# A change to a kernel

A Trainium2 kernel in raw Bass. Each change is traced through the code before it is run; then its result is given, and at the end why.

## The inputs

From the reference program:

~~~python
D_MODEL = 1024
BATCH = 1
SEQ = 256
DEPTH = 2
N_MIXERS = 2
N_CONV_LAYERS = (DEPTH + 1) // 2
N_POOL_LAYERS = DEPTH // 2
CONV_WIDTH = 3
POOL_WINDOWS = (2, 4, 8, 16)
N_POOL_GROUPS = len(POOL_WINDOWS)
POOL_GROUP_W = D_MODEL // N_POOL_GROUPS
N_KEYS = 128
N_EXPERTS = N_KEYS * N_KEYS
PEER_HEADS = 8
PEER_TOPK = 16
D_QUERY = 256
D_HALF = D_QUERY // 2
TOK_CHUNK = 128
N_MOD = 6
EPS = 1e-6
kernel_name = "hybrid_shortconv_pool_peer_adaln"
_drawn_inputs = setup_inputs
def setup_inputs(seed: int = 0) -> dict:
    key = jax.random.key(seed)
    ks = jax.random.split(key, 20)
    D = D_MODEL
    nrm = lambda k, shape, s: jax.random.normal(k, shape, jnp.float32) * s
    inv = D ** -0.5
    return {
        "x": nrm(ks[0], (BATCH, SEQ, D), 1.0),
        "c": nrm(ks[1], (BATCH, D), 1.0),
        "norm1_g": 1.0 + nrm(ks[2], (DEPTH, D), 0.05),
        "norm2_g": 1.0 + nrm(ks[3], (DEPTH, D), 0.05),
        "w_mod": nrm(ks[4], (DEPTH, D, N_MOD * D), 0.5 * inv),
        "b_mod": nrm(ks[5], (DEPTH, N_MOD * D), 0.02),
        "conv_w_in": nrm(ks[6], (N_CONV_LAYERS, D, 3 * D), inv),
        "conv_w": nrm(ks[7], (N_CONV_LAYERS, CONV_WIDTH, D), CONV_WIDTH ** -0.5),
        "conv_w_out": nrm(ks[8], (N_CONV_LAYERS, D, D), inv),
        "pool_w_in": nrm(ks[9], (N_POOL_LAYERS, D, D), inv),
        "pool_w_grp": nrm(ks[10], (N_POOL_LAYERS, N_POOL_GROUPS, POOL_GROUP_W, POOL_GROUP_W), POOL_GROUP_W ** -0.5),
        "pool_scale": 1.0 + nrm(ks[11], (N_POOL_LAYERS, D), 0.1),
        "pool_w_out": nrm(ks[12], (N_POOL_LAYERS, D, D), inv),
        "peer_w_q": nrm(ks[13], (DEPTH, D, PEER_HEADS * D_QUERY), inv),
        "peer_k1": nrm(ks[14], (DEPTH, N_KEYS, D_HALF), D_HALF ** -0.5),
        "peer_k2": nrm(ks[15], (DEPTH, N_KEYS, D_HALF), D_HALF ** -0.5),
        "peer_u": nrm(ks[16], (DEPTH, N_EXPERTS, D), inv),
        "peer_v": nrm(ks[17], (DEPTH, N_EXPERTS, D), 0.5),
        "final_g": 1.0 + nrm(ks[18], (D,), 0.05),
    }
def setup_inputs(seed=0):
    import zlib
    import numpy as np
    out = dict(_drawn_inputs(seed))
    spreads = {}
    factors = {}
    for name, (base, spread) in spreads.items():
        noise = np.random.default_rng([zlib.crc32(name.encode()), seed]).standard_normal(out[name].shape)
        drawn = base * np.exp(spread * noise) if base else spread * noise
        out[name] = __import__('jax').numpy.asarray(drawn.astype(out[name].dtype))
    for name, factor in factors.items():
        out[name] = (out[name] * factor).astype(out[name].dtype)
    return out
~~~

## The kernel

This version passes the check below. Parts that the changes do not touch are left out, as marked.

~~~python
from contextlib import ExitStack
import concourse.bass as bass
from concourse import mybir
F32 = mybir.dt.float32
F32R = mybir.dt.float32r
BF16 = mybir.dt.bfloat16
U32 = mybir.dt.uint32
ALU = mybir.AluOpType
ACT = mybir.ActivationFunctionType
AX_X = mybir.AxisListType.X
P = 128
D = 1024
DC = D // P
T = 256
TC = T // P
LAYERS = 2
NEXT = 5
MODS = 6
HEADS = 8
KEYS = 128
TOPK = 16
HALF = KEYS // 2
EPS = 1e-6
RING = 4
AHEAD = 3
WINDOWS = (16, 8, 4, 2)
PAD = max(WINDOWS)
TAPS = 3
SET = 8
SETS = P // SET
# ... lines 31 to 37 stand in the diff
LATE_S = LATE_T * WAYS // P
LATE_K = TOPK // WAYS
LATE_GROUPS = HALF // 2
TURN = 76
FIRST_SET = 80
BANKS = 4
FOLDS = BANKS + KEYS - FIRST_SET
PARTS = 3
CHUNK = 1024
CHUNKS = KEYS * P // CHUNK
WRING = 4
WTILES = 2
GROUPS = KEYS // WTILES
LOWEST = -3.0e38
C_C, C_N1, C_N2 = 0, 8, 24
C_BM = 40
C_CW = C_BM + LAYERS * MODS * DC
C_PS = C_CW + TAPS * DC
C_FG = C_PS + DC
C_IOTA = C_FG + DC
C_EYE = C_IOTA + P
C_CNT = C_EYE + P
SMALL = C_CNT + len(WINDOWS) * PAD
HEAD = [(1, 0, 1), (1, 1, 1), (1, 2, 2), (1, 4, 2), (1, 6, 2), (0, 0, 2), (0, 2, 2), (0, 4, 2), (0, 6, 1), (0, 7, 1)]
STREAM = [[("conv_in", 24), ("conv_out", 8), ("query", 16), ("up", KEYS), ("down", KEYS)],
          [("pool_in", 8), ("pool_group", 4), ("pool_out", 8), ("query", 16), ("up", KEYS), ("down", KEYS)]]
def places():
    at, n = {}, 0
    for layer, runs in enumerate(STREAM):
        for name, tiles in runs:
            at[layer, name] = n
            n += tiles
    return at, n
class Steps:
    def __init__(self, eng, sem):
        self.eng, self.sem, self.n = eng, sem, 0
    def did(self, ins):
        ins.then_inc(self.sem, 1)
        self.n += 1
        return self.n
    def need(self, value):
        self.eng.wait_ge(self.sem, value)
    def link(self, ins):
        self.need(self.did(ins))
def program(nc, small, x_in, k_t, w_mod, conv_in, conv_out, query, up, down, pool_in, pool_group, pool_out,
            x_spill, out):
    AT, TILES = places()
    tiles_of = {("conv_in", 0): conv_in, ("conv_out", 0): conv_out, ("pool_in", 1): pool_in,
                ("pool_group", 1): pool_group, ("pool_out", 1): pool_out}
    for layer in range(LAYERS):
        for name, src in (("query", query), ("up", up), ("down", down)):
            tiles_of[name, layer] = src[layer]
    with ExitStack() as ctx:
        def sb(name, shape, dt):
            return ctx.enter_context(nc.sbuf_tensor(name, shape, dt))
        def sem(name):
            return ctx.enter_context(nc.semaphore(name))
        A = sb("acts", [P, KEYS * T], F32)
        raw = sb("raw", [P, RING, D], F32)
        high = [sb(f"high{s}", [P, DC, P], F32R) for s in range(RING)]
        low = [sb(f"low{s}", [P, DC, P], F32R) for s in range(RING)]
        mov = sb("mov", [P, DC, 2, T], F32R)
# ... lines 100 to 116 left out
        wt = [added[:]] + [mov_h[:, RING + n].bitcast(F32) for n in range(WRING - 1)]
        table = [nc.dram_tensor(f"table{n}", (P * KEYS * P, 1), F32, kind="Internal").ap() for n in range(LAYERS)]
        rows = [v.rearrange("(p n) one -> p (n one)", p=P) for v in table]
        table2 = [nc.dram_tensor(f"late{n}", (P * KEYS * LATE_T, 1), F32, kind="Internal").ap() for n in range(LAYERS)]
        rows2 = [v.rearrange("(p n) one -> p (n one)", p=P) for v in table2]
        shelf = [nc.dram_tensor(f"shelf{n}", (LATE_S, P, 2 * P // WAYS), F32, kind="Internal").ap() for n in range(LAYERS)]
        wt2 = [mov_l[:, RING + n, 0:WTILES * LATE_T].bitcast(F32) for n in range(WRING)]
# ... lines 124 to 158 left out
        ROWS = TC * HEADS
        E = part(B0, TC * D).rearrange("p (tc n) -> p tc n", tc=TC)
        B1 = TURN * T
        Q = part(B1, 2 * HEADS * T).rearrange("p (n t) -> p n t", n=2 * HEADS)
        S = part(B1 + 4096, ROWS * 2 * KEYS)
        EQ = part(B1 + 8192, 2 * 2 * TOPK * TOPK)
# ... lines 165 to 170 left out
        AB = part(o + 1024, 4 * TOPK).bitcast(U32)
        EX = part(o + 1088, 2 * T)
        GT1 = part(o + 1600, P)
        PLACE = part(o + 1600 + P, TOPK)
# ... lines 175 to 179 left out
        v16 = part(o + 1888, 4 * TOPK).rearrange("p (r s n) -> p r s n", r=2, s=2)
        s3 = part(o + 1952, 4 * KEYS).rearrange("p (r s n) -> p r s n", r=2, s=2)
        cand = part(o + 2464, 2 * TOPK * TOPK).rearrange("p (r n) -> p r n", r=2)
        cand2 = part(o + 2976, 2 * TOPK * TOPK).rearrange("p (r n) -> p r n", r=2)
# ... lines 184 to 191 left out
        product = sem("product")
# ... lines 193 to 220 left out
        picked, landed, weighed = sem("picked"), sem("landed"), sem("weighed")
        zeroed = [sem(f"zeroed{n}") for n in range(LAYERS)]
        wt_in = [sem(f"wt_in{n}") for n in range(WRING)]
        packed, shelved, fetched = sem("packed"), sem("shelved"), sem("fetched")
        zeroed2 = [sem(f"zeroed2_{n}") for n in range(LAYERS)]
        late_in = [sem(f"late_in{n}") for n in range(LATE_S)]
        wt2_in = [sem(f"wt2_in{n}") for n in range(WRING)]
# ... lines 228 to 241 left out
        GROUP = range(AT[1, "pool_group"], AT[1, "pool_group"] + 4)
        def tile_row(s):
            return raw[:, s]
        def taken_of(n, v):
            return v[:, 0:D // 2] if isinstance(n, int) and n in GROUP else v
# ... lines 247 to 255 left out
        def _(sp):
            sp.sem_inc(mtile_used, 2)
            sp.sem_inc(next_used, NEXT)
            sp.dma_start(sm[:], small).then_inc(small_in, 16)
            def load(layer, name, j, s):
                n0 = AT[layer, name]
                static = isinstance(j, int)
                if not static or n0 + j >= RING:
                    sp.wait_ge(low_ready, j + (n0 - RING + 1))
                src = tiles_of[name, layer]
                src = src[j] if static else src[bass.ds(j, 1)].rearrange("a p n -> (a p) n")
                sp.dma_start(tile_row(s), src).then_inc(raw_full[s], 16)
            def load_mod(layer, m, k, t, slot):
                sp.wait_ge(mtile_used, t + 1)
                sp.dma_start(mtile[:, slot], w_mod[layer, k * P:(k + 1) * P, m * D:(m + 1) * D]
                             ).then_inc(mtile_in[slot], 16)
            for n, (m, k, ks) in enumerate(HEAD):
                if n == 2:
                    sp.dma_start(A[:, 0:DC * T], x_in).then_inc(x_in_s, 16)
                if n == len(HEAD) - 2:
                    load(0, "conv_in", 0, 0)
                sp.dma_start(mhead[:, m, k:k + ks],
# ... lines 278 to 282 left out
            for t in range(1, 32):
                if t < 24:
                    load(0, "conv_in", t, t % RING)
                elif t < 32:
                    load(0, "conv_out", t - 24, t % RING)
                for u in range(2 * DC):
                    if behind[u] == t:
                        load_mod(0, *mods[u], u, u % 2)
                if t in shift2:
                    n = shift2[t]
                    sp.wait_ge(macc_done, 1)
                    if n >= 2:
                        sp.wait_ge(shift2_in[n % 2], (n // 2) * 16)
                    sp.dma_start(mhead[:, 1, n], w_mod[0, n * P:(n + 1) * P, 3 * D:4 * D]
                                 ).then_inc(shift2_in[n % 2], 16)
            def run(layer, name, tiles, first=0):
                with sp.Fori(0, tiles // RING) as i:
                    for s in range(RING):
                        load(layer, name, i * RING + (first + s), s)
            def clear(layer, at):
                cols = bass.ds(at, CHUNK) if not isinstance(at, int) else slice(at, at + CHUNK)
                sp.dma_start(rows[layer][:, cols], nothing).then_inc(zeroed[layer], 16)
            def clear_late(layer, n):
                at = HALF * LATE_T + n * CHUNK
                sp.dma_start(rows2[layer][:, at:at + CHUNK], nothing).then_inc(zeroed2[layer], 16)
            sp.wait_ge(const_ready, 5)
            for layer in range(LAYERS):
                if layer == 1:
                    run(1, "pool_in", 8)
                    for q in range(4):
                        sp.wait_ge(low_ready, GROUP[q] - RING + 1)
                        sp.dma_start(raw[:, q, 0:D // 2], pool_group[q][:, 0:D // 2]).then_inc(raw_full[q], 16)
                    run(1, "pool_out", 8)
                for j in range(16):
                    load(layer, "query", j, j % RING)
                    if j % 2:
                        k = j // 2
                        if layer == 0:
                            sp.wait_ge(shift2_used, k + 1)
                        else:
                            sp.wait_ge(z_ready, DC)
                        sp.dma_start(mhead[:, 1, k], w_mod[layer, k * P:(k + 1) * P, 5 * D:6 * D]
                                     ).then_inc(gate2_in[k], 16)
                    elif layer == 0:
                        clear(0, j // 2 * CHUNK)
                if layer == 0:
                    for j in range(8):
                        load(0, "up", j, j % RING)
                        clear(0, (8 + j) * CHUNK)
                    with sp.Fori(0, CHUNKS // 2) as i:
                        for s in range(RING):
                            load(0, "up", i * RING + (8 + s), s)
                            if s % 2:
                                clear(1, i * (2 * CHUNK) + s // 2 * CHUNK)
                    done = 8 + CHUNKS // 2 * RING
                    for n in range(LAYERS * LATE_T * HALF // CHUNK):
                        load(0, "up", done + n, n % RING)
                        clear_late(n % LAYERS, n // LAYERS)
                    done += LAYERS * LATE_T * HALF // CHUNK
                else:
                    done = 0
                run(layer, "up", LATE_UP - done, done)
                sp.wait_ge(shelved, 16 * LATE_S * (layer + 1))
                sp.wait_ge(hot1_ready, layer * LAYER_SETS + LATE_SETS)
                sp.dma_start(spare[0], shelf[layer][0]).then_inc(fetched, 16)
# ... lines 348 to 356 stand in the diff
                if layer == 1:
                    run(1, "down", HALF - RING, HALF + RING)
                else:
                    sp.dma_start(keys, k_t[1]).then_inc(keys_in, 16)
                    for j in range(HALF):
                        if j >= RING:
                            load(0, "down", HALF + j, j % RING)
                        if j % 8 < NEXT:
                            t = j // 8 * NEXT + j % 8
                            m, k = t // DC, t % DC
                            sp.wait_ge(next_used, t + 1)
                            sp.dma_start(ntile[:, j % 8], w_mod[1, k * P:(k + 1) * P, m * D:(m + 1) * D]
                                         ).then_inc(next_in[j % 8], 16)
            for n in range(4):
                sp.wait_ge(xr_done, 4 * DC + 2 * n + 2)
                sp.dma_start(out[:, 2 * n * T:(2 * n + 2) * T],
                             A[:, B0 + 2 * n * T:B0 + (2 * n + 2) * T]).then_inc(stored, 16)
            sp.wait_ge(stored, 4 * 16)
        @block.gpsimd
        def _(pool):
            nc.gpsimd.memset(ones[:], 1.0).then_inc(const_ready, 1)
            nc.gpsimd.memset(eps[:], EPS).then_inc(const_ready, 1)
            nc.gpsimd.memset(zeros[:], 0.0).then_inc(const_ready, 1)
            nc.gpsimd.memset(macc[:, 2:MODS].rearrange("p m n -> p (m n)"), 0.0).then_inc(const_ready, 1)
            nc.gpsimd.memset(nothing, 0.0).then_inc(const_ready, 1)
            def add_gates(layer, p):
                pool.wait_ge(picked, layer * HEADS + p + 1)
                if layer or p:
                    pool.wait_ge(landed, 16 * TOPK * (layer * HEADS + p))
                for k in range(TOPK):
                    col = p * TOPK + k
                    nc.gpsimd.indirect_dma_start(
# ... lines 389 to 401 stand in the diff
                    pool.wait_ge(late_in[m], 16 * LATE_K * (layer * HEADS + h))
                col = h * LATE_K + k
                nc.gpsimd.indirect_dma_start(
                    table2[layer], bass.IndirectOffsetOnAxis(ap=LATE_AT[m][:, col:col + 1], axis=0),
                    LATE_GATE[m][:, col:col + 1], None,
                    compute_op=ALU.add).then_inc(late_in[m], 16)
            def fetch_late(layer, i, s, free):
                if free is not None:
                    pool.wait_ge(weighed2, free)
                n = WTILES * LATE_T
                at = i * (WRING * n) + (HALF * LATE_T + s * n)
                cols = bass.ds(at, n) if not isinstance(at, int) else slice(at, at + n)
                nc.gpsimd.dma_start(wt2[s], rows2[layer][:, cols]).then_inc(wt2_in[s], 16)
            for layer in range(LAYERS):
                pool.wait_ge(zeroed[layer], 16 * CHUNKS)
# ... lines 417 to 439 stand in the diff
                    fetch_late(layer, 0, s, layer * LATE_GROUPS - WRING + s + 1 if layer else None)
                with pool.Fori(0, LATE_GROUPS // WRING - 1) as i:
                    for s in range(WRING):
                        fetch_late(layer, i + 1, s, i * WRING + (layer * LATE_GROUPS + s + 1))
        @block.scalar
        def _(act):
            act.sem_inc(evac_act, 2)
            act.sem_inc(evac_dve, 2)
            def round_tile(n, s):
                act.wait_ge(product, n + 1)
                nc.scalar.activation(taken_of(n, flat(high[s])), taken_of(n, tile_row(s)), ACT.Copy
                                     ).then_inc(high_ready, 1)
            def arrived(k, s):
                act.wait_ge(raw_full[s], k * 16)
            def ahead(i, n0, s):
                t = s + AHEAD
                arrived(i + (n0 // RING + t // RING + 1), t % RING)
                round_tile(i * RING + (n0 + t), t % RING)
            def second_half(i, n, bank_, to):
                act.wait_ge(product, i * RING + (n + 1 + RING))
                nc.scalar.activation(to, bank_[:, T:2 * T], ACT.Copy).then_inc(half_out, 1)
            def load_table(func):
                warm_count[0] += 1
                nc.scalar.activation(warm[:], eps[:], func).then_inc(warmed, 1)
                act.wait_ge(warmed, warm_count[0])
            warm_count = [0]
            def square(c):
                nc.scalar.activation(sq[:, c], X[:, c], ACT.Square).then_inc(sq_done, 1)
            def norm(k):
                if k == 0:
                    act.wait_ge(x_in_s, 16)
                    for c in range(DC):
                        square(c)
                elif k % 2:
                    act.dma_start(x_spill, flat2(X)).then_inc(spilled, 16)
                act.wait_ge(stat_done, k + 1)
                nc.scalar.activation(sd, gp[:, 0, 0:TC], ACT.Sqrt, bias=eps[:, 0:1],
                                     scale=1.0 / D).then_inc(sd_done, 1)
                if k == 4:
                    return
                if k == 0:
                    for n in range(AHEAD):
                        arrived(1, n)
                        nc.scalar.activation(flat(high[n]), tile_row(n), ACT.Copy).then_inc(high_ready, 1)
                shift = mod[:, (3 * (k % 2)) * DC:(3 * (k % 2) + 1) * DC]
                act.wait_ge(mod_taken, 4 * (2, 4, 6, 6)[k])
                for c in range(DC):
                    act.wait_ge(xr_done, DC * k + c + 1)
                    nc.scalar.activation(mov_h[:, c], xr[:, c], ACT.Identity,
                                         bias=shift[:, c:c + 1]).then_inc(mh_done, 1)
            def flat2(v):
                return v.rearrange("p c t -> p (c t)")
            def split_z(free, ready):
                for c in range(DC):
                    act.wait_ge(*free(c))
                    act.wait_ge(*ready(c))
                    nc.scalar.activation(mov_h[:, c], Z[:, c], ACT.Copy).then_inc(mh_done, 1)
            def only_round(n0, tiles):
                with act.Fori(0, tiles // RING) as i:
                    for s in range(RING):
                        ahead(i, n0, s)
            def conv_in_rounds(n0):
                for t in range(3 * DC - 1):
                    ahead(t // RING, n0, t % RING)
                    if t % 3 == 0:
                        act.wait_ge(evac_dve, 2 + t)
                        act.wait_ge(product, n0 + t + 1 + RING)
# ... lines 507 to 521 left out
            for layer in range(LAYERS):
                norm_k = 2 * layer
                norm(norm_k)
                if layer == 0:
                    conv_in_rounds(AT[0, "conv_in"])
                    round_and_square(AT[0, "conv_out"], 24)
                else:
                    n0 = AT[1, "pool_in"]
                    for j in range(8):
                        ahead(j // RING, n0, j % RING)
                        act.wait_ge(product, n0 + j + 1 + RING)
                        nc.scalar.activation(UP[:, j, PAD:PAD + T], ps[:, j % 2, 0:T], ACT.Copy).then_inc(evac_dve, 1)
                    split_z(lambda c: (product, AT[1, "pool_group"] + RING), lambda c: (z_ready, c + 1))
                    n0 = AT[1, "pool_group"]
                    for j in range(4):
                        ahead(0, n0, j)
                        act.wait_ge(product, n0 + j + 1 + RING)
# ... lines 539 to 541 left out
                    round_and_square(AT[1, "pool_out"], 44)
                norm(norm_k + 1)
                n0 = AT[layer, "query"]
                load_table(ACT.Gelu)
                for s in range(RING):
                    ahead(0, n0, s)
                    if s < 2:
                        act.wait_ge(product, n0 + s + 1 + RING)
# ... lines 550 to 553 left out
                with act.Fori(0, 16 // RING - 1) as i:
                    for s in range(RING):
                        ahead(i, n0 + RING, s)
                        second_half(i, n0 + RING + s, ps[:, s % 2],
                                    A[:, bass.ds(i * (RING * T) + (B1 + (RING + s) * T), T)])
                act.wait_ge(evac_act, 2 + layer * (16 + KEYS) + 16)
                act.wait_ge(spilled, 16 * (layer + 1))
                n0 = AT[layer, "up"]
                def gelu(i, first, s):
                    ahead(i, n0 + first, s)
                    act.wait_ge(product, i * RING + (n0 + first + s + 1 + RING))
                    nc.scalar.activation(A[:, bass.ds(i * (RING * T) + (first + s) * T, T)],
                                         ps[:, s % 2, 0:T], ACT.Gelu).then_inc(evac_act, 1)
                def gelus(first, trips):
                    with act.Fori(0, trips) as i:
# ... lines 569 to 577 left out
                exps = {(HEADS + 1) * p + (11 if p else 9): p for p in range(HEADS)}
                for j in range(8, FIRST_SET):
                    if j in exps:
                        p = exps[j]
                        act.wait_ge(soft_in, HEADS * layer + p + 1)
                        sc = SC[:, TC * p * TOPK:TC * (p + 1) * TOPK]
# ... lines 584 to 588 left out
                def place(i, s):
                    return A[:, bass.ds(i * (RING * T) + (FIRST_SET + s) * T, T)]
# ... lines 591 to 597 left out
                for n in range(LATE_S):
                    t = LATE_T // LATE_S
# ... lines 600 to 602 left out
                with act.Fori(0, trips) as i:
# ... lines 604 to 611 left out
                def weight(g, s, group, late=None):
                    act.wait_ge(weighed, group + (layer * GROUPS + 1))
                    if late is not None:
                        act.wait_ge(weighed2, late + (layer * LATE_GROUPS + 1))
                    nc.scalar.activation(mov_h[:, s], A[:, bass.ds(g * T, T)] if not isinstance(g, int)
# ... lines 617 to 630 left out
                n0 = AT[layer, "down"]
                for half in range(2):
                    first = half * HALF
                    act.wait_ge(weighted, layer * LAYER_SETS + (SETS, LAYER_SETS)[half])
                    for s in range(2 if half == 0 else 0, AHEAD):
                        if half == 0:
                            act.wait_ge(block_left, layer * RING + s + 1)
                        else:
                            act.wait_ge(product, n0 + first + s + 1)
                        weight(first + s, s, (first + s) // WTILES, s // WTILES if half else None)
                    with act.Fori(0, HALF // RING - 1) as i:
                        for s in range(RING):
                            ahead(i, n0 + first, s)
                            weight(i * RING + (first + s + AHEAD), (s + AHEAD) % RING,
                                   i * (RING // WTILES) + (first + s + AHEAD) // WTILES,
                                   i * (RING // WTILES) + (s + AHEAD) // WTILES if half else None)
# ... lines 647 to 650 left out
                    weight(first + HALF - 1, RING - 1, (first + HALF - 1) // WTILES,
                           (HALF - 1) // WTILES if half else None)
# ... lines 653 to 674 left out
        def _(dve):
# ... lines 676 to 711 left out
            def finish_mod(layer, m0, m1):
# ... lines 713 to 719 left out
                else:
                    for r in range(4):
                        q = slice(32 * r, 32 * r + 32)
# ... lines 723 to 729 left out
            def norm(k, shift_last=None):
# ... lines 731 to 750 left out
                if k == 2:
                    rest_of(AT[1, "pool_in"] + 1)
# ... lines 753 to 772 left out
                if k == 2:
                    rest_of(AT[1, "pool_in"] + 2)
# ... lines 775 to 786 left out
            def bank(n0, j):
                slot(n0 + j)
                dve.wait_ge(product, n0 + j + 1 + RING)
# ... lines 790 to 798 left out
            def residual(n0, layer):
# ... lines 800 to 806 left out
                for c in range(DC):
# ... lines 808 to 818 left out
                    dve.wait_ge(product, n0 + c + 1 + RING)
# ... lines 820 to 828 left out
            def retrieval(layer, n0):
# ... lines 830 to 836 left out
                def index(p, r, side):
                    a = ((2 * p + r) * 2 + side) * TOPK
                    return IDX[:, a:a + TOPK]
                def best(p, r):
                    a = (2 * p + r) * TOPK
                    return SC[:, a:a + TOPK], FL[:, a:a + TOPK]
                def numbers(p):
                    cols = slice(2 * p * TOPK, 2 * (p + 1) * TOPK)
                    two = SC[:, cols].rearrange("p (r k) -> p r k", r=2)
                    top, total_ = RS[:, 2 * p:2 * p + 2], SUM[:, 2 * p:2 * p + 2]
                    n = 2 * TOPK
                    nc.vector.tensor_scalar(AB[:, 0:n], FL[:, cols], 4, None, ALU.logical_shift_right)
                    split = did(nc.vector.tensor_scalar(AB[:, n:2 * n], FL[:, cols], TOPK - 1, None,
# ... lines 850 to 852 left out
                    eq = EQ.rearrange("p (k n) -> p k n", n=TOPK)
                    same = did(nc.vector.tensor_tensor(
                        eq, AB.unsqueeze(2).broadcast_to([P, 4 * TOPK, TOPK]),
                        iota[:, 0:TOPK, 0].unsqueeze(1).broadcast_to([P, 4 * TOPK, TOPK]), ALU.is_equal))
                    yield
                    need(same)
                    for side in range(2):
                        e = EQ[:, side * 2 * TOPK * TOPK:(side + 1) * 2 * TOPK * TOPK]
                        e = e.rearrange("p (r k n) -> p r k n", r=2, n=TOPK)
                        i = IDX[:, 4 * p * TOPK:4 * (p + 1) * TOPK].rearrange("p (r s n) -> p r s n", r=2, s=2)
                        ins = nc.vector.tensor_tensor(e, e, i[:, :, side].unsqueeze(2)
                                                      .broadcast_to([P, 2, TOPK, TOPK]), ALU.mult)
                    chosen = did(ins)
                    dve.wait_ge(soft_exp, HEADS * layer + p + 1)
# ... lines 867 to 870 left out
                    for side in range(2):
                        ex = EX[:, side * T:(side + 1) * T].rearrange("p (r h k) -> p r h k", r=2, h=HEADS)[:, :, p]
                        e = EQ[:, side * 2 * TOPK * TOPK:(side + 1) * 2 * TOPK * TOPK]
                        ins = nc.vector.tensor_reduce(ex, e.rearrange("p (r k n) -> p r k n", r=2, n=TOPK), AX_X,
# ... lines 875 to 878 left out
                    if layer and p == 0:
                        dve.wait_ge(landed, 16 * TOPK * HEADS)
                    one = slice(p * TOPK, (p + 1) * TOPK)
                    placed = did(nc.vector.scalar_tensor_tensor(PLACE, EX[:, T:2 * T][:, one], float(KEYS),
                                                                EX[:, one], ALU.mult, ALU.add))
                    for r, to in ((0, GT0), (1, GT1)):
                        nc.vector.tensor_tensor(to[:, one], two[:, r], top[:, r:r + 1].broadcast_to([P, TOPK]),
                                                ALU.mult)
                    need(placed)
                    nc.vector.scalar_tensor_tensor(DEST[:, one], PLACE, float(P),
                                                   tok[:].broadcast_to([P, TOPK]),
                                                   ALU.mult, ALU.add).then_inc(picked, 1)
                before = iter(())
                for p in range(DC):
# ... lines 893 to 917 left out
                    m4 = did(nc.vector.tensor_tensor(
                        cand.rearrange("p r (a b) -> p r a b", a=TOPK),
                        v16[:, :, 0].unsqueeze(3).broadcast_to([P, 2, TOPK, TOPK]),
                        v16[:, :, 1].unsqueeze(2).broadcast_to([P, 2, TOPK, TOPK]), ALU.add))
# ... lines 922 to 931 left out
                    top = did(nc.vector.tensor_copy(RS[:, 2 * p:2 * p + 2],
                                                    turn(SC, TOPK)[:, 2 * p:2 * p + 2, 0]))
# ... lines 934 to 951 left out
                    sc = turn(SC, TOPK)[:, 2 * p:2 * p + 2]
                    nc.vector.tensor_tensor(sc, sc, RS[:, 2 * p:2 * p + 2].unsqueeze(2).broadcast_to([P, 2, TOPK]),
# ... lines 954 to 963 left out
                dve.wait_ge(picked, HEADS * (layer + 1))
# ... lines 965 to 986 left out
            def pack():
                t = slice(0, LATE_T)
                def ways(v):
                    return v[t].rearrange("p (h q k) -> p h q k", h=HEADS, q=WAYS)
                def to(a):
                    return PACK[t, :, a].rearrange("p q (h k) -> p h q k", h=HEADS)
# ... lines 993 to 1023 left out
            def weigh_first(layer, q):
                dve.wait_ge(wt_in[q % WRING], 16 * (layer * (GROUPS // WRING) + q // WRING + 1))
                a = A[:, WTILES * q * T:WTILES * (q + 1) * T].rearrange("p (g t) -> p g t", t=T)[:, :, 0:P]
                nc.vector.tensor_tensor(a, a, wt[q % WRING].rearrange("p (g t) -> p g t", t=P),
                                        ALU.mult).then_inc(weighed, 1)
            def weigh_late(layer, q):
                dve.wait_ge(wt2_in[q % WRING], 16 * (layer * (LATE_GROUPS // WRING) + q // WRING + 1))
                g0 = HALF + WTILES * q
                a = A[:, g0 * T:(g0 + WTILES) * T].rearrange("p (g t) -> p g t", t=T)[:, :, P:P + LATE_T]
                nc.vector.tensor_tensor(a, a, wt2[q % WRING].rearrange("p (g t) -> p g t", t=LATE_T),
                                        ALU.mult).then_inc(weighed2, 1)
            halves = [0]
            def fold(bank_, at):
                halves[0] += 1
                dve.wait_ge(half_out, halves[0])
                return nc.vector.tensor_tensor(A[:, at:at + T], bank_[:, 0:T], A[:, at:at + T], ALU.add)
# ... lines 1040 to 1045 left out
            for layer in range(LAYERS):
                if layer == 0:
                    norm(0, lambda: finish_mod(0, 0, 1))
                    n0 = AT[0, "conv_in"]
                    dve.wait_ge(const_ready, 4)
                    for j in range(DC):
# ... lines 1052 to 1057 left out
                        dve.wait_ge(product, n0 + 3 * j + 2 + RING)
# ... lines 1059 to 1071 left out
                        dve.wait_ge(product, n0 + 3 * j + 3 + RING)
# ... lines 1073 to 1086 left out
                    residual(AT[0, "conv_out"], 0)
                    norm(1)
                else:
                    norm(2)
                    n0 = AT[1, "pool_in"]
# ... lines 1092 to 1117 left out
                    n0 = AT[1, "pool_group"]
# ... lines 1119 to 1127 left out
                        dve.sem_inc(evac_dve, 1)
                        if j == 0:
                            slot(n0 + 1)
                    slot(n0 + 2)
                    slot(n0 + 3)
                    residual(AT[1, "pool_out"], 1)
                    norm(3)
                for j in range(16):
                    if j == 2:
                        dve.wait_ge(evac_act, 2 + layer * (16 + KEYS) + 2)
                    slot(AT[layer, "query"] + j)
                    if j >= 2:
                        fold(ps[:, j % 2], B1 + j * T).then_inc(evac_act, 1)
                    if j % 2:
                        k = j // 2
                        dve.wait_ge(gate2_in[k], (layer + 1) * 16)
                        if k:
                            dve.wait_ge(gate2_used, DC * layer + k)
                        add_mod(5, mhead[:, 1, k], k, k == 0).then_inc(gate2_used, 1)
                dve.wait_ge(gate2_used, DC * (layer + 1))
                quarters(5)
                def low_weight(g):
                    if g < KEYS:
                        s = g % RING
                        dve.wait_ge(wh_ready, g + (layer * KEYS + 1))
                        nc.vector.tensor_tensor(mov_l[:, s], A[:, g * T:(g + 1) * T], mov_h[:, s].bitcast(F32),
                                                ALU.subtract).then_inc(wl_ready, 1)
                n0 = AT[layer, "up"]
                retrieval(layer, n0)
                hots(0, 0)
                hots(0, 1)
                pack()
                dve.wait_ge(evac_act, 2 + layer * (16 + KEYS) + 16 + HALF)
                k = 0
                for j in range(FIRST_SET, KEYS):
                    if j == KEYS - 1:
                        weigh_first(layer, 0)
                        for g in range(2):
                            low_weight(g)
                    if j == FIRST_SET + 16:
                        dve.wait_ge(shelved, 16 * LATE_S * (layer + 1))
                    slot(n0 + j)
                    fold(side(j - FIRST_SET), j * T).then_inc(folded, 1)
                    place = (j - FIRST_SET) % 6
                    if place == 4:
                        weigh(layer, 0, k)
                        weigh(layer, 0, k + 1)
                        k += 2
                    elif place == 5 and k < SETS:
                        hots(0, k)
                    elif place == 0 and 0 < k < SETS:
                        hots(0, k + 1)
                n0 = AT[layer, "down"]
                weigh_first(layer, 1)
                low_weight(2)
                hots(1, LATE_SETS)
                hots(1, LATE_SETS + 1)
                dve.wait_ge(evac_act, 2 + (layer + 1) * (16 + KEYS))
                for j in range(HALF):
# ... lines 1187 to 1195 stand in the diff
                    if j >= HALF - 3:
                        weigh_late(layer, j - (HALF - 3))
                for g in range(AHEAD):
                    low_weight(HALF + g)
                for j in range(HALF - AHEAD):
                    slot(n0 + HALF + j)
                    low_weight(HALF + j + AHEAD)
                    if j == 0:
                        weigh_first(layer, GROUPS - 1)
                    if j % WTILES == 0 and j // WTILES + 3 < LATE_GROUPS:
                        weigh_late(layer, j // WTILES + 3)
                    i, q = j // 8, j % 8
                    if layer == 0 and q < NEXT:
                        t = i * NEXT + q
                        m, k = t // DC, t % DC
                        if m and k == 0:
                            dve.wait_ge(next_used, NEXT + t)
                            quarters(m - 1)
                        dve.wait_ge(next_in[q], i * 16 + 16)
                        if k:
                            dve.wait_ge(next_used, NEXT + t)
                        add_mod(m, ntile[:, q], k, k == 0).then_inc(next_used, 1)
                if layer == 0:
                    dve.wait_ge(next_used, NEXT + NEXT * DC)
                    quarters(NEXT - 1)
                def evac(b):
                    nc.vector.tensor_copy(E[:, b % 2, (b // 2) * 512:(b // 2 + 1) * 512], acc[:, b, :]
                                          ).then_inc(acc_out_dve, 1)
                def add_to_x(c0):
                    for c in range(c0, c0 + DC // 2):
                        if c % 2 == 0:
                            dve.wait_ge(back, (layer * DC + c) // 2 + 1)
                        nc.vector.scalar_tensor_tensor(X[:, c], turned_back(c),
                                                       mod[:, 5 * DC + c:5 * DC + c + 1], X[:, c],
                                                       ALU.mult, ALU.add).then_inc(x_ready, 1)
                dve.wait_ge(acc_done, 3 * layer + 2)
                evac(1)
                if layer == 0:
                    finish_mod(1, 0, NEXT)
                dve.wait_ge(reloaded, 16 * (layer + 1))
                add_to_x(0)
                for c in range(1, DC // 2):
                    dve.wait_ge(sq_done, (2 * layer + 2) * DC + c + 1)
                    if c > 1:
                        dve.wait_ge(half_done, layer * (DC // 2 - 1) + c - 1)
                    nc.vector.tensor_tensor(total, sq[:, 0] if c == 1 else total, sq[:, c],
                                            ALU.add).then_inc(half_done, 1)
                dve.wait_ge(product, n0 + KEYS + RING)
                evac(3)
                add_to_x(DC // 2)
                slot(n0 + KEYS - 3)
                dve.wait_ge(x_ready, DC * (layer + 1))
            norm(4)
        @block.tensor
        def _(pe):
            pe.sem_inc(product, RING)
            pe.wait_ge(const_ready, 3)
            sums = [0]
# ... lines 1254 to 1299 left out
            def first_two(layer, name, evac, evac0):
                late = name == "conv_in"
                pe.wait_ge(low_ready, AT[layer, name] + (1 if late else 2))
# ... lines 1303 to 1311 left out
                if late:
                    pe.wait_ge(low_ready, AT[layer, name] + 2)
# ... lines 1314 to 1316 left out
                for c in range(DC + lag):
                    if c < DC:
                        moving(c)
                        ins = one(0, high, mov_l, c, False, c == DC - 1)
                        if c == DC - 1:
                            ins.then_inc(product, 1)
                    if c >= lag:
                        ins = one(1, high, mov_l, c - lag, False, c - lag == DC - 1)
                ins.then_inc(product, 1)
# ... lines 1326 to 1347 left out
            def project(layer, name, i, s, evac, evac0, last=False):
                pe.wait_ge(low_ready, i * RING + (AT[layer, name] + s + 1))
# ... lines 1350 to 1358 left out
                if last:
                    pe.wait_ge(freed, (layer + 1) * DC)
                    pe.sem_inc(product, 1)
                else:
                    ins.then_inc(product, 1)
            def run(layer, name, tiles, evac, evac0, behind_norm=False):
                if behind_norm:
                    first_two(layer, name, evac, evac0)
                for s in range(2 if behind_norm else 0, RING):
                    project(layer, name, 0, s, evac, evac0)
                n = tiles // RING - 2
                if n:
                    with pe.Fori(0, n) as i:
                        for s in range(RING):
                            project(layer, name, i, RING + s, evac, evac0)
                for s in range(tiles - RING, tiles):
                    project(layer, name, 0, s, evac, evac0, name == "conv_in" and s == tiles - 1)
                if name != "query":
                    moved[0] += 1
            for layer in range(LAYERS):
# ... lines 1379 to 1386 left out
                if layer == 0:
# ... lines 1388 to 1391 left out
                    run(0, "conv_in", 24, evac_dve, 0, True)
# ... lines 1393 to 1400 left out
                else:
                    pe.wait_ge(evac_act, 2 + out_act)
                    run(1, "pool_in", 8, evac_dve, 32, True)
                    for s in range(RING):
                        pe.wait_ge(low_ready, AT[1, "pool_group"] + s + 1)
# ... lines 1406 to 1412 left out
                        ins.then_inc(product, 1)
                    moved[0] += 1
                    run(1, "pool_out", 8, evac_dve, 44)
# ... lines 1416 to 1419 left out
                run(layer, "query", 16, evac_act, out_act, True)
                n0 = AT[layer, "up"]
                def up_tile(i, first, s, per=RING):
# ... lines 1423 to 1426 left out
                    ins.then_inc(product, 1)
                def scores(n):
# ... lines 1429 to 1431 left out
                    elif n == 1:
# ... lines 1433 to 1455 left out
                with pe.Fori(0, (TURN - RING - 8) // RING) as i:
# ... lines 1457 to 1467 left out
                def late_tile(i, s, freeing=False):
                    pe.wait_ge(low_ready, i * 12 + (n0 + FIRST_SET + s + 1))
                    pe.wait_ge(folded, i * 12 + (layer * FOLDS + s + 1))
                    side_by_side(side(s), s % RING, freeing).then_inc(product, 1)
# ... lines 1472 to 1475 left out
                with pe.Fori(0, trips) as i:
# ... lines 1477 to 1483 left out
                n0 = AT[layer, "down"]
                for half in range(2):
                    def down_banks(s, banks, closing, opening=False):
                        for b in banks:
                            tok = slice(b % 2 * P, (b % 2 + 1) * P)
                            cols = slice(b // 2 * 512, (b // 2 + 1) * 512)
                            for n, (v, w) in enumerate(((high, mov_h), (low, mov_h), (high, mov_l))):
                                ins = nc.tensor.matmul(acc[:, b, :], w[:, s, tok], flat(v[s])[:, cols],
# ... lines 1492 to 1499 left out
                    def down_tile(i, s, per=RING, opening=False):
                        arrived(i, s, per)
                        down_banks(s % RING, range(4), False, opening).then_inc(product, 1)
                    if half == 0:
# ... lines 1504 to 1509 left out
                        with pe.Fori(0, late - 1) as i:
# ... lines 1511 to 1515 left out
                        with pe.Fori(0, HALF // 8 - late) as i:
                            for s in range(8):
                                down_tile(i, 8 * late + s, 8)
                    else:
                        with pe.Fori(0, HALF // RING - 2) as i:
# ... lines 1521 to 1536 left out
                for s in range(RING):
                    down_banks(s, (2, 3), s == RING - 1).then_inc(product, 1)
# ... lines 1539 to 1549 left out
def kernel(**inputs):
# ... lines 1551 to 1560 left out
    groups = len(WINDOWS)
    pool_in = tiles(a["pool_w_in"][0]).reshape(groups, -1, P, D)[::-1].reshape(DC, P, D)
    pool_scale = a["pool_scale"].reshape(groups, -1)[::-1].reshape(1, D)
    pool_out = a["pool_w_out"][0].reshape(groups, -1, D)[::-1].reshape(D, D)
# ... lines 1565 to 1568 left out
        np.broadcast_to(np.arange(P, dtype=np.float32), (P, P)), np.eye(P, dtype=np.float32),
        np.broadcast_to(counts, (P, counts.size))], axis=1)
    order = [g * DC + j for j in range(DC) for g in (1, 2, 0)]
    grp = a["pool_w_grp"][0][::-1].reshape(4, 2, P, 2, P).transpose(0, 2, 3, 1, 4).reshape(4, P, 4 * P)
    arrays = {
# ... lines 1574 to 1581 left out
        "down": a["peer_v"].reshape(LAYERS, KEYS, P, D),
# ... lines 1583 to 1597 left out
~~~

## The check

Each version is built for the chip and then run in the instruction-level simulator with its race detector on. The run must end, and the outputs must be finite and agree with the reference within bounds. A version can fail by a data race, a semaphore race, a deadlock, NaN or inf, wrong values, a read of memory that it has not written, or a refusal by the build. The simulator fills memory that was never written with NaN and refuses most reads of bytes that still belong to an earlier tile.

## Change 1, to the kernel above

~~~diff
--- before.py
+++ after.py
@@ -31,7 +31,6 @@
 PAIRS = SET // 2
 LATE_T = 64
 LATE_UP = 108
-LATE_FIRST = 3
 LATE_SETS = LATE_T // SET
 LAYER_SETS = 2 * SETS - LATE_SETS
 WAYS = 4
@@ -348,9 +347,28 @@
                 for n in (1, 2):
                     sp.dma_start(spare[n], shelf[layer][1][:, (n - 1) * LN:n * LN]).then_inc(fetched, 16)
                 run(layer, "up", KEYS - LATE_UP, LATE_UP)
-                run(layer, "down", HALF)
+                def fetch(i, s, free):
+                    if free is not None:
+                        sp.wait_ge(weighed, free)
+                    n = WTILES * P
+                    at = i * (WRING * n) + s * n
+                    cols = bass.ds(at, n) if not isinstance(at, int) else slice(at, at + n)
+                    sp.dma_start(wt[s], rows[layer][:, cols]).then_inc(wt_in[s], 16)
+                for j in range(2 * RING):
+                    load(layer, "down", j, j % RING)
+                    if j < WRING:
+                        if j == 0:
+                            sp.wait_ge(landed, 16 * TOPK * HEADS * (layer + 1))
+                        elif j == 1:
+                            sp.wait_ge(product, AT[layer, "down"] + RING)
+                        fetch(0, j, layer * GROUPS - WRING + j + 1 if layer else None)
+                with sp.Fori(0, (HALF - 2 * RING) // RING) as i:
+                    for s in range(RING):
+                        load(layer, "down", i * RING + (2 * RING + s), s)
+                        fetch(i + 1, s, i * WRING + (layer * GROUPS + s + 1))
                 for q in range(RING):
                     load(layer, "down", HALF + q, q)
+                    fetch(GROUPS // WRING - 1, q, (layer + 1) * GROUPS - 2 * WRING + q + 1)
                 sp.wait_ge(wl_ready, (2 * layer + 1) * HALF)
                 sp.wait_ge(spilled, 16 * (layer + 1))
                 sp.dma_start(A[:, 0:DC * T], x_spill).then_inc(reloaded, 16)
@@ -389,13 +407,6 @@
                         table[layer], bass.IndirectOffsetOnAxis(ap=DEST[:, col:col + 1], axis=0),
                         GT0[:, col:col + 1], None,
                         compute_op=ALU.add).then_inc(landed, 16)
-            def fetch(layer, i, s, free):
-                if free is not None:
-                    pool.wait_ge(weighed, free)
-                n = WTILES * P
-                at = i * (WRING * n) + s * n
-                cols = bass.ds(at, n) if not isinstance(at, int) else slice(at, at + n)
-                nc.gpsimd.dma_start(wt[s], rows[layer][:, cols]).then_inc(wt_in[s], 16)
             def add_late(layer, n, k):
                 h, m = n // LATE_S, n % LATE_S
                 if k == 0 and (layer or h):
@@ -417,23 +428,12 @@
                 for p in range(HEADS):
                     add_gates(layer, p)
                 pool.wait_ge(landed, 16 * TOPK * HEADS * (layer + 1))
-                fetch(layer, 0, 0, layer * GROUPS - WRING + 1 if layer else None)
                 pool.wait_ge(zeroed2[layer], 16 * (LATE_T * HALF // CHUNK))
                 pool.wait_ge(fetched, 16 * 3 * (layer + 1))
-                for n in range(LATE_FIRST):
+                for n in range(LATE_S * HEADS):
                     for k in range(LATE_K):
                         add_late(layer, n, k)
                 pool.wait_ge(product, AT[layer, "down"] + RING)
-                for s in range(1, WRING):
-                    fetch(layer, 0, s, layer * GROUPS - WRING + s + 1 if layer else None)
-                groups = LATE_S * HEADS
-                for i in range(groups - LATE_FIRST):
-                    for s in range(WRING):
-                        fetch(layer, i + 1, s, layer * GROUPS + i * WRING + s + 1)
-                        add_late(layer, LATE_FIRST + i, s)
-                for i in range(groups - LATE_FIRST, GROUPS // WRING - 1):
-                    for s in range(WRING):
-                        fetch(layer, i + 1, s, layer * GROUPS + i * WRING + s + 1)
                 for n in range(LATE_S):
                     pool.wait_ge(late_in[n], 16 * LATE_K * HEADS * (layer + 1))
                 for s in range(WRING):
@@ -1187,9 +1187,10 @@
                     slot(n0 + j)
                     if j + AHEAD < HALF:
                         low_weight(j + AHEAD)
-                    if j < 4:
-                        weigh_first(layer, j + 2)
-                    elif j >= 7:
+                    if j < 7:
+                        if j % 2 == 0:
+                            weigh_first(layer, j // 2 + 2)
+                    else:
                         weigh_first(layer, j - 1)
                     if j % 8 == (2 if j >= 8 else 3) and j // 8 * 2 < SETS - LATE_SETS:
                         two_sets(1, j // 8 * 2 + LATE_SETS)
~~~

### Trace

1. The hunks, in order.
 - Constants: `LATE_FIRST = 3` is dropped; its printed uses are in the pool block.
 - SP: `run(layer, "down", HALF)` becomes eight unrolled loads, then a 14-trip Fori, then the four `HALF + q` loads. SP now issues all `wt[s]` fetches (DRAM `rows[layer]` into `added` and `mov_h[:, 5..7]`-style slots), increments `wt_in[s]`, and waits on `landed`, `product` and `weighed`.
 - Pool: `fetch` is removed.
 - Pool: all `LATE_S * HEADS` = 2*8 = 16 `add_late` groups run before the `product` wait; the fetch waits on `weighed` leave the pool queue.
 - DVE: groups 2..5 of `weigh_first` move from j = 0..3 to j = 0, 2, 4, 6.

2. Coverage of groups. GROUPS = 128/2 = 64. `fetch(0, j)` for j = 0..3 gives groups 0..3. The Fori has (64-8)/4 = 14 trips, so `fetch(i + 1, s)` gives 4..59. The tail `fetch(15, q)` gives 60..63. Columns start at group*256 and the last ends at 16384 = KEYS*P. Each `wt_in[s]` receives 16 increments of 16 per layer, which matches `16 * (layer * (GROUPS // WRING) + q // WRING + 1)`. Loads are 0..7, 8..63, 64..67, so the next `run(1, "down", HALF - RING, HALF + RING)` starts at 68. No tile is lost or doubled.

3. Reuse of a `wt` slot. Group q may overwrite group q-4 when `weighed` reaches layer*64 + q-3. In the Fori, q = 4i+4+s gives 4i+s+1, the printed value. In the tail, q = 60 gives 57; the printed value is 64-8+0+1 = 57. For layer 1, groups 0..3 wait for 61..64. DVE increments `weighed` in group order (0 at j = 127, 1 after the loop, 2..5, then j-1 for 6..62, 63 later). Each overwrite therefore follows the read, and two DMAs never share one `wt_in` in flight, the hazard the Trainium skill's DMA page warns of. This closes.

4. Data in the table before the fetch. Does SP know the clears and additions have landed? SP waits `landed` for 16*TOPK*HEADS*(layer+1), the full total of all additions, so every DMA has completed. Pool had waited `zeroed[layer]` for all chunks before issuing those additions, so the clears precede them too. Layer 1 additions come only after pool's own full `landed` wait, so SP's count cannot be filled by another layer. Closed.

5. Destination bytes. `added` (wt[0]) was formerly written by pool after the same `landed` wait; SP inherits pool's order through those completions. `mov_h[:, RING + n]` is read by up-phase matmuls. SP waits `product` at `AT[layer, "down"] + RING` before `fetch(0, 1)`; `pe.sem_inc(product, RING)` makes that value mean that all up tiles have finished. Closed. The DMA is plain F32 to a F32 view with no cast, which the DMA page allows from SP; `bass.ds` on `rows` already appears in `clear`.

6. What does `slot(n)` produce? Its body is left out, but callers fix it: down ends with `slot(n0 + KEYS - 3)`, then `norm(2)` calls `rest_of(AT[1, "pool_in"] + 1)` and `+ 2`. That series is unbroken if slot(n) makes the low part of tile n+3. It matches AHEAD = 3 on ACT. So after slot(j), low_ready is n0+j+4.

7. Deadlock at the turn from up to down? SP now holds load 1 behind `landed` and load 2 behind `product`.
 - Load 0 waits low_ready >= AT-3, long met. `landed` needs only pool's `add_gates`, which wait on `picked` from the retrieval in the up phase. No down tile feeds that.
 - DVE slot(126) needs down tile 1: load 1 follows `fetch(0, 0)`, which in layer 1 needs weighed 61 from layer 0.
 - DVE j = 127 runs `weigh_first(layer, 0)`, served by `fetch(0, 0)`, then `low_weight(0)` and `(1)`, then slot(127), which needs down tile 2, hence load 2, hence all up tiles complete.
 - PE tile 127 needs low of tile 127, made by slot(124), and folded for s = 47, that is layer*52+48. With BANKS = 4 initial counts that is fold of j = 123. Both precede. So PE reaches the count without slot(127).
 - ACT's `ahead` for up tile 127 rounds down tile 2 and may stall for it, but PE tile 127 does not need that step. The exact position of ACT's first two `weight` calls lies in omitted lines; either order relative to this `ahead` works, because load 2 needs neither weight. The cycle does not form.

8. Steady state. DVE at j calls slot(j), needing load j+3. Before load j+3 SP must have issued the fetch after load j+2, which is group j-2, needing weighed j-5, that is, group j-6. By then DVE has done group j-2 (j >= 8). Trip check at j = 6: load 9 follows fetch of group 4, which needs weighed 1, met. At j = 62: load 65 follows group 60, needing weighed 57, group 56, done at j = 57.
 The other direction: `weigh_first(q)` at j = q+1 needs the fetch after load q+4, which waits for low of tile q, slot(q-3), done. Early cases: j = 0 needs group 2 after load 2; j = 2 needs group 3; j = 4 needs group 4 after load 8, low of tile 4, slot(1); j = 6 needs group 5 after load 9, slot(2). j = 63 needs group 62 after load 66, low of tile 62, slot(59). All met.
 Second half j = 0: slot(64) needs load 67, after group 62 (weighed 59); then group 63 needs weighed 60. Met.

9. Do delayed groups 2..5 starve ACT? `low_weight(j + 3)` precedes `weigh_first` and needs group (j+3)//2. j = 0: group 1, done. j = 1: group 2, done at 0. j = 3: group 3, done at 2. j = 5: group 4, done at 4. j = 7: group 5, done at 6. j = 9: group 6, done at 7. From there weighing runs ahead. The tight cases all hold by one step.

10. Pool. `add_late` for n = 0..15 waits `late_in[m]` at 16*4*(layer*8+h) before reuse; the addends come from `spare`, covered by `fetched`, and the table by `zeroed2`. Nothing in these depends on `product`. Before `fetch_late` remain both the `product` wait, guarding `mov_l` slots 4..7, and the full `late_in` waits of 16*4*8*(layer+1). The lost `weighed` waits guarded only `wt`. `wt_in` no longer implies pool progress; does DVE lean on that? `weigh_late` waits `wt2_in`, issued after all `late_in`, so late work keeps its own chain. The placement of `spare` is in omitted lines; the printed reads of it move only earlier.

11. Later SP work (`wl_ready`, spill reload, `run` from 68) now follows fetch 63, which needs only weighed 60 of 64, reached at j = 60 in the first half. No later SP item feeds that.

12. Weighing: no fault was found. The riskiest access is `fetch` on the in-order SP queue between tile loads; it closes by the slack of step 8 and, at the turn, by PE tile 127 needing only slot(124) and fold 123. Remaining doubt rests on omitted lines: ACT's late-up schedule and the overlays of `added` and `spare`. The forecast is that the check passes.

Verdict before the run: it passes the check (chance of passing: 87 in 100).

### Result

The version passed the check. It also gave the right result on a Trainium2 chip.

## Why change 1 passed

A near version failed with a data race:

~~~text
RaceCondition: Single-core race (core 0)
WRITE(mov) without proper synchronization with prior op READ(mov) which is PE instruction #4224, but this WRITE is only synchronized with PE instructions through #3627. The current op is SDMA packets on SWDGE queue 0 (qPoolDynamic) engines 0,1,2,3,4,5,6,7,8,9,10,11,12,13,14,15 (#192 on engine 0).
Prior Instruction I-11617 :  PE Matmult out=[dt.float32@acc_set+512:[[2048, 128], [1, 512]]] in=[dt.float32r@mov_set+2048:[[4096, 128], [1, 512]], dt.float32r@high1_set+512:[[1024, 128], [1, 128]]] start_tensor_calc=False stop_tensor_calc=False tile_size=(128, 128) tile_position=(0, 0) 
[cut]
~~~

From that version to this one:

~~~diff
--- before.py
+++ after.py
@@ -434,4 +434,5 @@
                     for k in range(LATE_K):
                         add_late(layer, n, k)
+                pool.wait_ge(product, AT[layer, "down"] + RING)
                 for n in range(LATE_S):
                     pool.wait_ge(late_in[n], 16 * LATE_K * HEADS * (layer + 1))
~~~

The place most easily broken is `fetch_late`. It writes `wt2[s]`, which is `mov_l[:, RING + n, 0:WTILES * LATE_T]`, inside the `mov` that the up projection still streams. With `fetch` moved to SP, Pool has no `wt` fetch left, and `pool.wait_ge(product, AT[layer, "down"] + RING)` looks like a leftover. It is what orders these writes after all up tiles, since `pe.sem_inc(product, RING)` makes that value mean that every earlier tile has finished.

The near version lacks only that line. Its message shows a `qPoolDynamic` write to `mov` synchronized with PE through #3627, while PE #4224 still reads `mov_set+2048` with 512 columns against `high1_set+512`. Offset 2048 is chunk 4: 256 `mov_h` columns, then 256 `mov_l` columns, where `wt2[0]` lies. The message does not print the write's address; `fetch_late` is the writer, since the Pool block is printed whole and its other DMAs add into `table` and `table2` in DRAM. The `late_in`, `fetched` and `zeroed2` waits order additions, not all the up matmuls.

SP's own writes to `mov_h` chunks 4 to 6 have a separate wait of the same value before `fetch(0, 1)`. The rule, that a matmul's completion must be waited for before a DMA overwrites its operand, comes from the code and message.

The trace in hindsight. Step 10 decided it: it names "the `product` wait, guarding `mov_l` slots 4..7", the line the near version lacks; step 5 does the same for SP's `mov_h` writes. Step 1 is false in "`mov_h[:, 5..7]`-style slots": `RING + n` for n = 0..2 gives 4 to 6. The counts in steps 2 to 4, 7 to 9 and 11 recompute as stated. Step 6 inferred `slot` from its callers, and steps 7 and 8 rest on that; step 7 also left ACT's late-up order open, and step 10 the placement of `spare`. The pass settles, for this run, that the SP queue forms no deadlock at the turn and that the overlays of `added` and `spare` raise no race. The chip's right result agrees.

To carry over. When one engine's DMA fetches move to another queue, check for each wait left behind which later DMA on the old queue still overwrites the same tensor, and give the new queue its own wait.
